# A change to a kernel

A Trainium2 kernel in Tile. Each change is traced through the code before it is run; then its result is given, and at the end why.

## The inputs

From the reference program:

~~~python
D_MODEL = 1024
BATCH = 1
SEQ = 512
DEPTH = 1
PLE_DIM = 256
HEAD_DIM = 64
BRANCH_WIDTH = D_MODEL // 2
N_BRANCHES = 3
NSA_HEADS = BRANCH_WIDTH // HEAD_DIM
NSA_KV_GROUPS = 2
NSA_HPG = NSA_HEADS // NSA_KV_GROUPS
NSA_KV_WIDTH = NSA_KV_GROUPS * HEAD_DIM
NSA_GATE_WIDTH = 3 * NSA_HEADS
CMP_BLOCK = 32
CMP_STRIDE = 16
CMP_HIDDEN = 2 * HEAD_DIM
SEL_BLOCK = 64
SEL_TOPK = 16
WINDOW = 512
Q_BLOCK = 128
SG_GROUPS = 8
SG_CHUNK = 128
RWKV_HEADS = BRANCH_WIDTH // HEAD_DIM
DECAY_LORA = 64
AAA_LORA = 64
RK_SHIFT_WIDTH = 3 * BRANCH_WIDTH + DECAY_LORA + AAA_LORA
IN_SIZES = (BRANCH_WIDTH, 6 * NSA_KV_WIDTH, NSA_GATE_WIDTH, BRANCH_WIDTH,
            BRANCH_WIDTH, BRANCH_WIDTH, BRANCH_WIDTH,
            RK_SHIFT_WIDTH, BRANCH_WIDTH, N_BRANCHES * D_MODEL)
N_IN = 7 * BRANCH_WIDTH + 6 * NSA_KV_WIDTH + NSA_GATE_WIDTH + RK_SHIFT_WIDTH + N_BRANCHES * D_MODEL
NORM_EPS = 1e-6
LN_EPS = 1e-5
GN_EPS = 64e-5
MASK_NEG = -1e30
FORCE_BONUS = 1e4
~~~

The reference program's inputs, by name, type and shape:

~~~text
x: float32 [1, 512, 1024]
p: float32 [1, 1, 512, 256]
norm_g: float32 [1, 1024]
w_in: float32 [1, 1024, 9112]
cmp_w1: float32 [1, 2, 32, 64, 128]
cmp_w2: float32 [1, 2, 128, 64]
cmp_pe: float32 [1, 2, 32, 64]
sg_ln_g: float32 [1, 512]
sg_ln_b: float32 [1, 512]
sg_w: float32 [1, 8, 128, 128]
sg_b: float32 [1, 8, 128]
rk_mu: float32 [1, 1664]
rk_w0: float32 [1, 512]
rk_w2: float32 [1, 64, 512]
rk_a0: float32 [1, 512]
rk_a2: float32 [1, 64, 512]
rk_kk: float32 [1, 8, 64]
rk_ka: float32 [1, 8, 64]
rk_rk: float32 [1, 8, 64]
rk_lnx_g: float32 [1, 512]
rk_lnx_b: float32 [1, 512]
w_branch: float32 [1, 3, 512, 1024]
w_o: float32 [1, 1024, 1024]
ple_norm_g: float32 [1, 1024]
w_ple_gate: float32 [1, 1024, 1024]
w_ple_proj: float32 [1, 256, 1024]
final_norm_g: float32 [1024]
~~~

## The kernel

This version passes the check below.

~~~python
import math
from contextlib import ExitStack
import concourse.bass as bass
import concourse.tile as tile
from concourse import mybir
from concourse.masks import make_identity
from concourse._compat import with_exitstack
F32 = mybir.dt.float32
R = mybir.dt.float32r
BF = mybir.dt.bfloat16
AF = mybir.ActivationFunctionType
OP = mybir.AluOpType
AX = mybir.AxisListType
PSUM = bass.MemoryType.PSUM
NEG = -1e30
WE, NR, NH, NL = 1024,2,3,3
C0 = math.exp(-0.5)
O_NQ, O_NKC, O_NVC, O_NKS, O_NVS, O_NKW, O_NVW = 0, 512, 640, 768, 896, 1024, 1152
O_NZ, O_SU, O_SV, O_SZ, O_RS, O_RZ, O_MG = 1304, 1816, 2328, 2840, 3352, 5016, 5528
def f(ap):
    return ap.bitcast(F32)
@with_exitstack
def hybrid_kernel(ctx, tc, x, p, norm_g, w_in, cmp_w1, cmp_w2, cmp_pe, sg_ln_g, sg_ln_b, sg_w, sg_b,
                  rk_mu, rk_w0, rk_w2, rk_a0, rk_a2, rk_kk, rk_ka, rk_rk, rk_lnx_g, rk_lnx_b,
                  w_branch, w_o, ple_norm_g, w_ple_gate, w_ple_proj, final_norm_g, out, dbg=None):
    nc = tc.nc
    V, S, G, PE, SY = nc.vector, nc.scalar, nc.gpsimd, nc.tensor, nc.sync
    x, p, w_in = x[0], p[0, 0], w_in[0]
    w_branch, w_o, w_pg, w_pp = w_branch[0], w_o[0], w_ple_gate[0], w_ple_proj[0]
    out = out[0]
    def dump(name, ap):
        if dbg is not None and name in dbg:
            SY.dma_start(dbg[name], ap)
    const = ctx.enter_context(tc.tile_pool(name="const", bufs=1))
    wp = ctx.enter_context(tc.tile_pool(name="wp", bufs=2))
    kp_ctx = ExitStack()
    keep = kp_ctx.enter_context(tc.tile_pool(name="keep", bufs=1))
    pmm = ctx.enter_context(tc.tile_pool(name="pmm", bufs=2, space=PSUM))
    def mm(o, a, b, start, stop, **kw):
        PE.matmul(o, a, b, start=start, stop=stop, **kw)
    ph_ = {"l": V}
    def wload(segs, nk):
        n = sum(s[2] for s in segs)
        m = nk * n
        raw = wp.tile([128, WE], F32, tag="wr", name="wr", bufs=NR)
        h = wp.tile([128, WE], R, tag="wh", name="wh", bufs=NH)
        l = wp.tile([128, WE], R, tag="wl", name="wl", bufs=NL)
        v = raw[:, :m].rearrange("p (k n) -> p k n", n=n)
        o = 0
        for w, c0, cn, k0 in segs:
            SY.dma_start(v[:, :, o:o + cn], w.rearrange("(k p) c -> p k c", p=128)[:, k0:k0 + nk, c0:c0 + cn])
            o += cn
        S.copy(h[:, :m], raw[:, :m])
        ph_["l"].tensor_tensor(l[:, :m], raw[:, :m], f(h[:, :m]), OP.subtract)
        return (h[:, :m].rearrange("p (k n) -> p k n", n=n), l[:, :m].rearrange("p (k n) -> p k n", n=n))
    def wparts(segs, nk):
        per = WE // sum(s[2] for s in segs)
        hs, ls = [], []
        for k0 in range(0, nk, per):
            kn = min(per, nk - k0)
            h, l = wload([(w, c0, cn, k0) for w, c0, cn in segs], kn)
            for k in range(kn):
                hs.append(h[:, k, :])
                ls.append(l[:, k, :])
        return hs, ls
    ident = const.tile([128, 128], F32, name="ident")
    make_identity(nc, ident)
    identb = const.tile([128, 128], BF, name="identb")
    V.tensor_copy(identb, ident)
    trib = const.tile([128, 128], BF, name="trib")
    G.memset(trib, 0.0)
    G.affine_select(out=trib, in_=trib, pattern=[[-1, 128]], compare_op=OP.is_ge, fill=NEG, base=0,
                    channel_multiplier=1)
    cmask = const.tile([128, 4, 32], F32, name="cmask")
    G.memset(cmask, 0.0)
    G.affine_select(out=cmask, in_=cmask, pattern=[[128, 4], [-16, 32]], compare_op=OP.is_ge, fill=NEG,
                    base=-31, channel_multiplier=1)
    rowm = const.tile([128, 1], F32, name="rowm")
    G.memset(rowm, 1.0)
    G.affine_select(out=rowm, in_=rowm, pattern=[[0, 1]], compare_op=OP.is_ge, fill=0.0, base=-31,
                    channel_multiplier=1)
    gmask = const.tile([128, 2, 64], F32, name="gmask")
    G.memset(gmask, 1.0)
    for r in (0, 64):
        for ar in range(2):
            G.affine_select(out=gmask[r:r + 64, ar, :], in_=gmask[r:r + 64, ar, :], pattern=[[1, 64]],
                            compare_op=OP.is_ge, fill=0.0, base=ar - 1, channel_multiplier=-1)
    smask = const.tile([128, 8, 64], F32, name="smask")
    G.memset(smask, 1.0)
    G.memset(smask[:, :, 0:1], 0.0)
    tri = const.tile([128, 128], F32, name="tri")
    G.memset(tri, 1.0)
    G.affine_select(out=tri, in_=tri, pattern=[[1, 128]], compare_op=OP.is_ge, fill=0.0, base=0,
                    channel_multiplier=-1)
    mhalf = const.tile([128, 32], F32, name="mhalf")
    G.memset(mhalf, -0.5)
    bones = const.tile([128, 128], F32, name="bones")
    G.memset(bones, 0.0)
    G.memset(bones[0:64, 0:64], 1.0)
    G.memset(bones[64:128, 64:128], 1.0)
    hind = const.tile([128, 4, 8], F32, name="hind")
    G.memset(hind, 0.0)
    for q in range(4):
        for e in range(2):
            G.memset(hind[e * 64:e * 64 + 64, q, 2 * q + e:2 * q + e + 1], 1.0)
    prow = const.tile([128, 128], F32, name="prow")
    G.memset(prow, 0.0)
    pcol = {}
    row = 0
    pls = []
    for nm, src in (("norm_g", norm_g), ("mu", rk_mu), ("w0", rk_w0), ("a0", rk_a0),
                    ("kk", rk_kk.rearrange("o h j -> o (h j)")), ("ka", rk_ka.rearrange("o h j -> o (h j)")),
                    ("rk", rk_rk.rearrange("o h j -> o (h j)")), ("lnx_g", rk_lnx_g), ("lnx_b", rk_lnx_b),
                    ("ple_g", ple_norm_g), ("sg_b", sg_b.rearrange("o g t -> o (g t)"))):
        n = src.shape[1] // 128
        pls.append((prow[row:row + n, :], src[0].rearrange("(a b) -> a b", b=128)))
        pcol[nm] = row
        row += n
    pcol["pe"] = row
    for kv in range(2):
        for lh in range(2):
            pls.append((prow[row + kv * 16:row + kv * 16 + 16, lh * 64:lh * 64 + 64],
                        cmp_pe[0, kv, lh * 16:lh * 16 + 16, :]))
    row += 32
    assert row <= 128
    def load_params():
        for o, i in pls:
            S.dma_start(o, i)
    par = const.tile([128, 128], F32, name="par")
    def pc(nm, i=0, n=1):
        return par[:, pcol[nm] + i:pcol[nm] + i + n]
    hp_ctx = ExitStack()
    hp = hp_ctx.enter_context(tc.tile_pool(name="hp", bufs=1, side="right"))
    hH = hp.tile([128, 8, 512], R, name="hH")
    hL = hp.tile([128, 8, 512], R, name="hL")
    def fm_block(c0, n, evac, w=None, srcH=None, srcL=None, nk=8, pool=None):
        hs, ls = wparts([(w_in if w is None else w, c0, n)], nk)
        sH, sL = (hH, hL) if srcH is None else (srcH, srcL)
        ps = pmm.tile([128, 512], F32, tag="mm", name="mm_ps")
        for k in range(nk):
            mm(ps[:n], hs[k], sH[:, k, :], k == 0, False)
            mm(ps[:n], hs[k], sL[:, k, :], False, False)
            mm(ps[:n], ls[k], sH[:, k, :], False, k == nk - 1)
        evac(ps)
    def tm_chunk(segs, srcH, srcL, nk, evac):
        n = sum(s[2] for s in segs)
        hs, ls = wparts(segs, nk)
        for t in range(4):
            ts = slice(t * 128, (t + 1) * 128)
            ps = pmm.tile([128, 512], F32, tag="mm", name="mm_ps")
            for k in range(nk):
                mm(ps[:, :n], srcH[:, k, ts], hs[k], k == 0, False)
                mm(ps[:, :n], srcH[:, k, ts], ls[k], False, False)
                mm(ps[:, :n], srcL[:, k, ts], hs[k], False, k == nk - 1)
            evac(t, ps)
    xp_ctx = ExitStack()
    xp = xp_ctx.enter_context(tc.tile_pool(name="xp", bufs=1))
    xps = xp_ctx.enter_context(tc.tile_pool(name="xps", bufs=2, space=PSUM))
    pt = xp.tile([128, 4, 256], F32, name="pt")
    SY.dma_start(pt, p.rearrange("(t q) d -> q t d", q=128))
    xs_ = xp.tile([128, 4, 1024], F32, name="xs_")
    ssx = xp.tile([128, 4], F32, name="ssx")
    rsx = xp.tile([128, 4], F32, name="rsx")
    for t in range(4):
        S.dma_start(xs_[:, t, :], x[t * 128:(t + 1) * 128, :])
    load_params()
    dr = {}
    for nm, w in (("su", 512), ("sv", 512), ("sz", 512), ("pp", 1024)):
        dr[nm] = tc.dram_tile([512, w], F32, name="dr_" + nm)
    pH = xp.tile([128, 2, 512], R, name="pH")
    pL = xp.tile([128, 2, 512], R, name="pL")
    for k in range(2):
        ps = xps.tile([128, 512], F32, tag="xt", name="pt_ps")
        for t in range(4):
            PE.transpose(ps[:, t * 128:(t + 1) * 128], pt[:, t, k * 128:(k + 1) * 128], ident)
        S.copy(pH[:, k, :], ps)
        V.tensor_tensor(pL[:, k, :], ps, f(pH[:, k, :]), OP.subtract)
    for cc in range(2):
        def ev_p(t, ps, cc=cc):
            st = xp.tile([128, 512], F32, tag="pst", name="pst", bufs=3)
            S.copy(st, ps)
            SY.dma_start(dr["pp"][t * 128:(t + 1) * 128, cc * 512:cc * 512 + 512], st)
        tm_chunk([(w_pp, cc * 512, 512)], pH, pL, 2, ev_p)
    pp_ps = xps.tile([128, 128], F32, tag="xt", name="par_ps")
    PE.transpose(pp_ps, prow, ident)
    V.tensor_copy(par, pp_ps)
    for t in range(4):
        ts = slice(t * 128, (t + 1) * 128)
        sqj = xp.tile([128, 1024], F32, tag="sqj", name="sqj", bufs=2)
        S.activation(sqj, xs_[:, t, :], AF.Square, accum_out=ssx[:, t:t + 1])
        V.tensor_scalar(rsx[:, t:t + 1], ssx[:, t:t + 1], 1.0 / 1024, 1e-6, op0=OP.mult, op1=OP.add)
        G.tensor_tensor(rsx[:, t:t + 1], rsx[:, t:t + 1], mhalf[:, 0:1], OP.pow)
        V.tensor_scalar(xs_[:, t, :], xs_[:, t, :], rsx[:, t:t + 1], None, op0=OP.mult)
        for a in range(2):
            ks = slice(4 * a, 4 * a + 4)
            ps = xps.tile([128, 4, 128], F32, tag="xt", name="xt_ps")
            for k in range(4):
                PE.transpose(ps[:, k, :], xs_[:, t, (4 * a + k) * 128:(4 * a + k + 1) * 128], ident)
            tg = xp.tile([128, 4, 128], F32, tag="tg", name="tg", bufs=2)
            V.tensor_tensor(tg, ps, pc("norm_g", 4 * a, 4).unsqueeze(2).to_broadcast([128, 4, 128]), OP.mult)
            S.copy(hH[:, ks, ts], tg)
            V.tensor_tensor(hL[:, ks, ts], tg, f(hH[:, ks, ts]), OP.subtract)
    xp_ctx.close()
    hw = const.tile([128, 3, 4], F32, name="hw")
    V.tensor_scalar(hw[:, 0, :], pc("w0", 0, 4), 0.5, None, op0=OP.mult)
    V.tensor_scalar(hw[:, 1, :], pc("a0", 0, 4), 0.5, None, op0=OP.mult)
    V.tensor_scalar(hw[:, 2, :], pc("ka", 0, 4), 0.5, None, op0=OP.mult)
    kam = const.tile([128, 4], F32, name="kam")
    V.tensor_scalar(kam, hw[:, 2, :], -1.0, 1.0, op0=OP.mult, op1=OP.add)
    nsaY = keep.tile([128, 4, 512], F32, name="nsaY")
    AR = keep.tile([128, 2, 4, 512], F32, name="AR")
    kt_, rt = AR[:, 0], AR[:, 1]
    vt = keep.tile([128, 4, 512], F32, name="vt")
    wla = keep.tile([128, 512], F32, name="wla")
    nsa_ctx = ExitStack()
    nsa = nsa_ctx.enter_context(tc.tile_pool(name="nsa", bufs=1))
    qst = nsa.tile([128, 4, 2, 512], R, name="qst")
    kst = [nsa.tile([128, 2, 2, 512], R, name=f"kst{b}") for b in range(2)]
    vst = nsa.tile([128, 4, 2, 2, 128], R, name="vst")
    kcst = nsa.tile([128, 2, 64], R, name="kcst")
    vcst = nsa.tile([32, 2, 128], R, name="vcst")
    gate = nsa.tile([128, 4, 24], F32, name="gate")
    cp_ctx = ExitStack()
    cpp = cp_ctx.enter_context(tc.tile_pool(name="cpp", bufs=1))
    cps = cp_ctx.enter_context(tc.tile_pool(name="cps", bufs=1, space=PSUM))
    kc2 = cpp.tile([128, 2, 2, 512], F32, name="kc2")
    def ev_v(t, ps):
        pv = ps[:, 0:256].rearrange("p (b g d) -> p b g d", b=2, g=2)
        S.copy(vst[:, t, :, :, 0:64], pv)
        V.tensor_tensor(vst[:, t, :, :, 64:128], pv, f(vst[:, t, :, :, 0:64]), OP.subtract)
        S.activation(gate[:, t, :], ps[:, 256:280], AF.Tanh, scale=0.5)
        V.tensor_scalar(gate[:, t, :], gate[:, t, :], 0.5, 0.5, op0=OP.mult, op1=OP.add)
    tm_chunk([(w_in, O_NVS, 128), (w_in, O_NVW, 152)], hH, hL, 8, ev_v)
    ph_["l"] = G
    for q in range(4):
        def ev_q(ps, q=q):
            S.activation(qst[0:64, q, 0, :], ps[0:64], AF.Copy, scale=0.125)
            S.activation(qst[64:128, q, 1, :], ps[64:128], AF.Copy, scale=0.125)
            V.scalar_tensor_tensor(qst[64:128, q, 0, :], ps[0:64], 0.125, f(qst[0:64, q, 0, :]),
                                   op0=OP.mult, op1=OP.subtract)
            V.scalar_tensor_tensor(qst[0:64, q, 1, :], ps[64:128], 0.125, f(qst[64:128, q, 1, :]),
                                   op0=OP.mult, op1=OP.subtract)
        fm_block(O_NQ + 128 * q, 128, ev_q)
    G.memset(kc2[64:128, :, :, 496:512], 0.0)
    for kv in range(2):
        def ev_c(ps, kv=kv):
            for g in range(2):
                S.copy(kc2[0:64, kv, g, :], ps[g * 64:g * 64 + 64, :])
                S.copy(kc2[64:128, kv, g, 0:496], ps[g * 64:g * 64 + 64, 16:512])
        fm_block(O_NKC + 128 * kv, 128, ev_c)
    for b in range(2):
        def ev_k(ps, b=b):
            K = kst[b]
            for g in range(2):
                a, o = (slice(0, 64), slice(64, 128)) if g == 0 else (slice(64, 128), slice(0, 64))
                S.copy(K[a, g, 0, :], ps[a])
                S.copy(K[o, g, 0, :], ps[a])
                V.tensor_tensor(K[a, g, 1, :], ps[a], f(K[a, g, 0, :]), OP.subtract)
                V.tensor_tensor(K[o, g, 1, :], ps[a], f(K[a, g, 0, :]), OP.subtract)
        fm_block((O_NKS, O_NKW)[b], 128, ev_k)
    w2t = cpp.tile([128, 2, 128], F32, name="w2t")
    for kv in range(2):
        for d in range(2):
            SY.dma_start(w2t[:, kv, d * 64:d * 64 + 64], cmp_w2[0, kv])
    for kv in range(2):
        w1t = cpp.tile([128, 16, 128], F32, tag="w1t", name="w1t")
        for lh in range(2):
            SY.dma_start(w1t[lh * 64:lh * 64 + 64], cmp_w1[0, kv, lh * 16:lh * 16 + 16].rearrange("l d h -> d l h"))
        blk = cpp.tile([128, 16, 64], F32, tag="blk", name="blk")
        src = kc2[:, kv].rearrange("p g (n l) -> p l (g n)", l=16)
        V.tensor_tensor(blk, src, pc("pe", kv * 16, 16).unsqueeze(2).to_broadcast([128, 16, 64]), OP.add)
        hid = cps.tile([128, 64], F32, tag="hid", name="hid")
        for l in range(16):
            mm(hid, w1t[:, l, :], blk[:, l, :], l == 0, l == 15)
        th = cpp.tile([128, 64], F32, tag="th", name="th")
        S.activation(th, hid, AF.Tanh, scale=0.5)
        sl = cpp.tile([128, 64], F32, tag="sl", name="sl")
        V.scalar_tensor_tensor(sl, th, 1.0, hid, op0=OP.add, op1=OP.mult)
        if kv == 0:
            pk = cps.tile([128, 64], F32, tag="pk", name="pk")
            mm(pk, w2t[:, 0, :], sl, True, True)
            S.activation(kcst[:, 0, :], pk, AF.Copy, scale=0.5)
            V.scalar_tensor_tensor(kcst[:, 1, :], pk, 0.5, f(kcst[:, 0, :]), op0=OP.mult, op1=OP.subtract)
        else:
            for g in range(2):
                pk = cps.tile([32, 64], F32, tag="pk", name="pk")
                mm(pk, sl[:, g * 32:g * 32 + 32], w2t[:, 1, 0:64], True, True)
                S.activation(vcst[:, g, 0:64], pk, AF.Copy, scale=0.5)
                V.scalar_tensor_tensor(vcst[:, g, 64:128], pk, 0.5, f(vcst[:, g, 0:64]),
                                       op0=OP.mult, op1=OP.subtract)
    cp_ctx.close()
    at_ctx = ExitStack()
    ap_ = at_ctx.enter_context(tc.tile_pool(name="att", bufs=2))
    aps = at_ctx.enter_context(tc.tile_pool(name="aps", bufs=1, space=PSUM))
    for i in range(4):
        isl = slice(i * 128, (i + 1) * 128)
        W = (i + 1) * 128
        sc = aps.tile([128, 8, 32], F32, tag="pt", name="sc_c", bufs=2)
        for h in range(8):
            g = h // 4
            mm(sc[:, h, :], qst[:, h // 2, h % 2, isl], kcst[:, 0, g * 32:g * 32 + 32], True, False)
            mm(sc[:, h, :], qst[:, h // 2, h % 2, isl], kcst[:, 1, g * 32:g * 32 + 32], False, True)
        pcm = ap_.tile([128, 8, 32], F32, tag="pcm", name="pcm")
        mx8 = ap_.tile([128, 8], F32, tag="mx8", name="mx8")
        sm8 = ap_.tile([128, 8], F32, tag="sm8", name="sm8")
        V.tensor_tensor(pcm, sc, cmask[:, i:i + 1, :].to_broadcast([128, 8, 32]), OP.add)
        V.tensor_reduce(mx8, pcm, axis=AX.X, op=OP.max)
        V.tensor_tensor(pcm, pcm, mx8.unsqueeze(2).to_broadcast([128, 8, 32]), OP.subtract)
        S.activation(pcm, pcm, AF.Exp)
        V.tensor_reduce(sm8, pcm, axis=AX.X, op=OP.add)
        V.reciprocal(sm8, sm8)
        gv = gate[:, i, :].rearrange("p (h b) -> p b h", b=3)
        if i == 0:
            V.scalar_tensor_tensor(sm8, sm8, rowm, gv[:, 0, :], op0=OP.mult, op1=OP.mult)
        else:
            V.tensor_tensor(sm8, sm8, gv[:, 0, :], OP.mult)
        V.tensor_tensor(pcm, pcm, sm8.unsqueeze(2).to_broadcast([128, 8, 32]), OP.mult)
        for g in range(2):
            o_ps = aps.tile([128, 512], F32, tag="o", name="o_ps", bufs=2)
            first = True
            for b in range(2):
                P = ap_.tile([128, 4, 512], F32, tag="P", name="P")
                mx = ap_.tile([128, 4], F32, tag="mx", name="mx")
                sm = ap_.tile([128, 4], F32, tag="sm", name="sm")
                for hh in range(4):
                    h = g * 4 + hh
                    s_ps = aps.tile([128, 512], F32, tag="s", name="s_ps", bufs=2)
                    qs = qst[:, h // 2, h % 2, isl]
                    mm(s_ps[:, :W], qs, kst[b][:, g, 0, :W], True, False)
                    mm(s_ps[:, :W], qs, kst[b][:, g, 1, :W], False, False)
                    mm(s_ps[:, i * 128:W], identb, trib, False, True)
                    V.tensor_reduce(mx[:, hh:hh + 1], s_ps[:, :W], axis=AX.X, op=OP.max, negate=True)
                    S.activation(P[:, hh, :W], s_ps[:, :W], AF.Exp, bias=mx[:, hh:hh + 1],
                                 accum_out=sm[:, hh:hh + 1])
                V.reciprocal(sm, sm)
                V.tensor_tensor(sm, sm, gv[:, 1 + b, g * 4:g * 4 + 4], OP.mult)
                for hh in range(4):
                    V.tensor_scalar(P[:, hh, :W], P[:, hh, :W], sm[:, hh:hh + 1], None, op0=OP.mult)
                for kt in range(i + 1):
                    p_ps = aps.tile([128, 512], F32, tag="pt", name="p_ps", bufs=2)
                    for hh in range(4):
                        PE.transpose(p_ps[:, hh * 128:hh * 128 + 128], P[:, hh, kt * 128:kt * 128 + 128], ident)
                    ph = ap_.tile([128, 512], R, tag="ph", name="ph", bufs=3)
                    pl = ap_.tile([128, 512], R, tag="pl", name="pl", bufs=3)
                    S.copy(ph, p_ps)
                    V.tensor_tensor(pl, p_ps, f(ph), OP.subtract)
                    mm(o_ps, vst[:, kt, b, g, :], ph, first, False)
                    first = False
                    mm(o_ps[0:64], vst[:, kt, b, g, 0:64], pl, False, False)
            p_ps = aps.tile([128, 512], F32, tag="pt", name="p_ps", bufs=2)
            for hh in range(4):
                PE.transpose(p_ps[0:32, hh * 128:hh * 128 + 128], pcm[:, g * 4 + hh, :], ident)
            ph = ap_.tile([128, 512], R, tag="ph", name="ph", bufs=3)
            pl = ap_.tile([128, 512], R, tag="pl", name="pl", bufs=3)
            S.copy(ph[0:32], p_ps[0:32])
            V.tensor_tensor(pl[0:32], p_ps[0:32], f(ph[0:32]), OP.subtract)
            mm(o_ps[0:64], vcst[:, g, 0:64], pl[0:32], False, False)
            mm(o_ps, vcst[:, g, :], ph[0:32], False, True)
            ot = ap_.tile([64, 512], F32, tag="ot", name="ot")
            S.copy(ot, o_ps[64:128])
            o4 = o_ps.rearrange("p (a e t) -> p a e t", a=2, e=2)
            t4 = ot.rearrange("p (a e t) -> p a e t", a=2, e=2)
            for e in range(2):
                V.tensor_tensor(nsaY[e * 64:e * 64 + 64, 2 * g:2 * g + 2, isl], o4[0:64, :, e, :], t4[:, :, e, :],
                                OP.add)
    at_ctx.close()
    nsa_ctx.close()
    dump("nsaY", nsaY)
    sh_ctx = ExitStack()
    shp = sh_ctx.enter_context(tc.tile_pool(name="shp", bufs=1, side="right"))
    Sb = [shp.tile([128, 513], F32, name=f"Sb{i}") for i in range(2)]
    for i in range(2):
        G.memset(Sb[i][:, 0:1], 0.0)
    for b in range(13):
        def ev_s(ps, b=b):
            sb = Sb[b % 2]
            S.copy(sb[:, 1:513], ps)
            d = shp.tile([128, 512], F32, tag="d", name="d", bufs=2)
            G.tensor_tensor(d, sb[:, 0:512], sb[:, 1:513], OP.subtract)
            o = (rt, kt_, vt)[b // 4][:, b % 4, :] if b < 12 else wla
            V.scalar_tensor_tensor(o, d, pc("mu", b), sb[:, 1:513], op0=OP.mult, op1=OP.add)
        fm_block(O_RS + 128 * b, 128, ev_s)
    sh_ctx.close()
    dump("rt", rt)
    dump("kt", kt_)
    dump("vt", vt)
    st_ctx = ExitStack()
    stp = st_ctx.enter_context(tc.tile_pool(name="stp", bufs=2))
    rk_ctx = ExitStack()
    rp = rk_ctx.enter_context(tc.tile_pool(name="rp", bufs=1))
    rps = rk_ctx.enter_context(tc.tile_pool(name="rps", bufs=1, space=PSUM))
    Gt = rp.tile([128, 2, 4, 8, 2, 64], F32, name="Gt")
    SV = rp.tile([128, 8, 2, 4, 64], F32, name="SV")
    BKt = rp.tile([128, 8, 4, 2, 64], F32, name="BKt")
    Dt = rp.tile([128, 4, 8], F32, name="Dt")
    G.memset(SV[0:64, 0, 0], 0.0)
    G.memset(SV[64:128, 0, 1], 0.0)
    pr_ctx = ExitStack()
    pr = pr_ctx.enter_context(tc.tile_pool(name="pr", bufs=1))
    w2s = pr.tile([128, 512], F32, name="w2s")
    SY.dma_start(w2s[0:64], rk_w2[0])
    SY.dma_start(w2s[64:128], rk_a2[0])
    S.activation(wla[0:64], wla[0:64], AF.Tanh)
    for t in range(4):
        ps = rps.tile([128, 4, 128], F32, tag="g", name="v_ps", bufs=2)
        for q in range(4):
            PE.transpose(ps[:, q, :], vt[:, q, t * 128:(t + 1) * 128], ident)
        for u in range(2):
            c = 2 * t + u
            S.copy(SV[64:128, c, 0], ps[u * 64:u * 64 + 64, :, 0:64])
            S.copy(SV[0:64, c, 1], ps[u * 64:u * 64 + 64, :, 64:128])
    ss_ps = rps.tile([128, 4, 8], F32, tag="g", name="ss_ps", bufs=2)
    sqs = []
    for q in range(4):
        sq = pr.tile([128, 512], F32, tag=("sig", "cum", "E2", "ta")[q], name="sq")
        S.activation(sq, kt_[:, q, :], AF.Square, scale=pc("kk", q))
        sqs.append(sq)
    for t in range(4):
        for q in range(4):
            mm(ss_ps[:, t, :], sqs[q][:, t * 128:(t + 1) * 128], hind[:, q, :], q == 0, q == 3)
    rin = pr.tile([128, 4, 8], F32, name="rin")
    V.tensor_scalar(rin, ss_ps, 1e-24, None, op0=OP.max)
    G.tensor_tensor(rin, rin, mhalf.rearrange("p (a b) -> p a b", b=8), OP.pow)
    hi = pr.tile([40, 4, 128], R, name="hi")
    rT = pr.tile([40, 512], R, name="rT")
    V.memset(f(hi), 0.0)
    V.memset(f(rT), 0.0)
    hi_ps = rps.tile([8, 4, 128], F32, tag="g", name="hi_ps", bufs=2)
    for q in range(4):
        PE.transpose(hi_ps[:, q, :], hind[:, q, :], ident)
    S.copy(hi[0:8], hi_ps)
    S.copy(hi[32:40], hi_ps)
    rT_ps = rps.tile([8, 512], F32, tag="g", name="rT_ps", bufs=2)
    for t in range(4):
        PE.transpose(rT_ps[:, t * 128:(t + 1) * 128], rin[:, t, :], ident)
    S.copy(rT[0:8], rT_ps)
    V.tensor_tensor(rT[32:40], rT_ps, f(rT[0:8]), OP.subtract)
    for q in range(4):
        def tl(nm, shape=(128, 512), bufs=1):
            return pr.tile(list(shape), F32, tag=nm, name=nm, bufs=bufs)
        zw = rps.tile([128, 512], F32, tag="g", name="zw", bufs=2)
        mm(zw, w2s[0:64, q * 128:(q + 1) * 128], wla[0:64], True, True)
        sig = tl("sig")
        S.activation(sig, zw, AF.Tanh, scale=0.5, bias=hw[:, 0, q:q + 1])
        V.tensor_scalar(sig, sig, 0.5, 0.5, op0=OP.mult, op1=OP.add)
        cum = tl("cum")
        V.tensor_tensor_scan(cum, smask.rearrange("p a b -> p (a b)"), sig, 0.0, op0=OP.mult, op1=OP.add)
        E1 = tl("E1", (128, 8, 65))
        G.memset(E1[:, :, 0:1], 1.0)
        cumv = cum.rearrange("p (c t) -> p c t", t=64)
        S.activation(E1[:, :, 1:65], cumv, AF.Exp, scale=-C0)
        E2 = tl("E2")
        S.activation(E2, cum, AF.Exp, scale=C0)
        G.tensor_copy(Dt[:, q, :], E1[:, :, 64])
        za = rps.tile([128, 512], F32, tag="g", name="za", bufs=2)
        mm(za, w2s[64:128, q * 128:(q + 1) * 128], wla[64:128], True, True)
        ta = tl("ta")
        S.activation(ta, za, AF.Tanh, scale=0.5, bias=hw[:, 1, q:q + 1])
        m1 = tl("m1")
        V.tensor_scalar(m1, ta, hw[:, 2, q:q + 1], kam[:, q:q + 1], op0=OP.mult, op1=OP.add)
        V.tensor_scalar(ta, ta, 0.5, 0.5, op0=OP.mult, op1=OP.add)
        ri = rps.tile([128, 512], F32, tag="g", name="ri", bufs=2)
        mm(ri, hi[:, q, :], rT, True, True)
        kkn = tl("kkn")
        V.scalar_tensor_tensor(kkn, kt_[:, q, :], pc("kk", q), ri, op0=OP.mult, op1=OP.mult)
        V.tensor_tensor(m1, kt_[:, q, :], m1, OP.mult)
        v3 = lambda a: a.rearrange("p (c t) -> p c t", t=64)
        V.scalar_tensor_tensor(v3(kt_[:, q, :]), v3(kkn), -1.0, E1[:, :, 0:64], op0=OP.mult, op1=OP.mult)
        G.tensor_tensor(kkn, kkn, ta, OP.mult)
        bk = pr.tile([128, 8, 3, 64], F32, tag="bk", name="bk")
        V.tensor_tensor(bk[:, :, 1, :], v3(m1), v3(E2), OP.mult)
        V.tensor_tensor(bk[:, :, 0, :], v3(kkn), v3(E2), OP.mult)
        S.copy(bk[64:128, :, 2, :], bk[64:128, :, 0, :])
        G.tensor_tensor(m1, rt[:, q, :], m1, OP.mult)
        V.tensor_tensor(v3(rt[:, q, :]), v3(rt[:, q, :]), E1[:, :, 1:65], OP.mult)
        bor = pr.tile([128, 128], F32, tag="bor", name="bor")
        V.tensor_scalar(bor, bones, pc("rk", q), None, op0=OP.mult)
        bo = rps.tile([128, 512], F32, tag="g", name="bo", bufs=2)
        mm(bo, bor, m1, True, True)
        V.tensor_tensor(vt[:, q, :], bo, vt[:, q, :], OP.mult)
        for e in range(2):
            r0 = e * 64
            for c0 in (0, 4):
                ps = rps.tile([128, 4, 2, 64], F32, tag="g", name="g_ps", bufs=2)
                for c in range(c0, c0 + 4):
                    cs = slice(c * 64, c * 64 + 64)
                    st = bk[r0:r0 + 64, c, e:e + 2, :].rearrange("p s t -> p (s t)")
                    mm(ps[:, c - c0], st, AR[r0:r0 + 64, :, q, cs], True, True)
                V.tensor_tensor(Gt[:, e, q, c0:c0 + 4], ps,
                                gmask.unsqueeze(1).to_broadcast([128, 4, 2, 64]), OP.mult)
        bkp = bk[:, :, 0:2, :]
        V.tensor_tensor(bkp, bkp, E1[:, :, 64:65].unsqueeze(3).to_broadcast([128, 8, 2, 64]), OP.mult)
        for c0 in (0, 4):
            ps = rps.tile([128, 4, 128], F32, tag="g", name="bk_ps", bufs=2)
            for c in range(c0, c0 + 4):
                PE.transpose(ps[:, c - c0, :], bkp[:, c].rearrange("p s t -> p (s t)"), ident)
            S.copy(BKt[:, c0:c0 + 4, q, 0, :], ps[:, :, 0:64])
            S.copy(BKt[0:64, c0:c0 + 4, q, 1, :], ps[64:128, :, 64:128])
            S.copy(BKt[64:128, c0:c0 + 4, q, 1, :], ps[0:64, :, 64:128])
    pr_ctx.close()
    dump("Gt", Gt)
    dump("BKt", BKt)
    ch_ctx = ExitStack()
    iv = ch_ctx.enter_context(tc.tile_pool(name="iv", bufs=1))
    Ml = iv.tile([128, 32, 32], F32, name="Ml")
    Xl = iv.tile([128, 32, 32], F32, name="Xl")
    tmp = iv.tile([128, 1024], F32, name="itmp")
    X11 = tmp.rearrange("p (a b) -> p a b", b=32)
    Tt = Ml
    XT = iv.tile([128, 32, 64], F32, name="XT")
    G.memset(XT, 0.0)
    def pview(Q):
        e, blk = Q // 2, Q % 2
        return Gt[32 * Q:32 * Q + 32, e, :, :, 0, 32 * blk:32 * blk + 32].rearrange("p q c t -> p t (q c)")
    for Q in range(4):
        V.transpose(Ml[32 * Q:32 * Q + 32], pview(Q))
    G.memset(Xl, 0.0)
    G.memset(Xl.rearrange("p a b -> p (a b)")[:, 0:1024:33], 1.0)
    for s in range(31):
        n, j = 31 - s, s + 1
        tv = tmp[:, :n * j].rearrange("p (a b) -> p a b", b=j)
        V.tensor_tensor(tv, Ml[:, s + 1:32, s:s + 1].to_broadcast([128, n, j]),
                        Xl[:, s:s + 1, 0:j].to_broadcast([128, n, j]), OP.mult)
        V.tensor_tensor(Xl[:, s + 1:32, 0:j], Xl[:, s + 1:32, 0:j], tv, OP.add)
    for Q in range(4):
        blk = Q % 2
        rs = slice(32 * Q, 32 * Q + 32)
        V.transpose(XT[rs, :, 32 * blk:32 * blk + 32].rearrange("p a t -> p t a"), Xl[rs])
        if blk == 0:
            V.transpose(X11[rs].rearrange("p a t -> p t a"), Xl[rs].rearrange("p t s -> p s t"))
    iv_ps = [rps.tile([128, 16, 32], F32, tag=f"y{a}", name="iv_ps") for a in range(2)]
    for e in range(2):
        a = slice(e * 64, e * 64 + 32)
        o = slice(e * 64 + 32, e * 64 + 64)
        for m in range(32):
            mm(iv_ps[m // 16][o, m % 16, :], Gt[a, e, m // 8, m % 8, 0, 32:64], X11[a, m, :], True, True)
        for w in range(2):
            (S.copy if e else V.tensor_copy)(Tt[o, 16 * w:16 * w + 16, :], iv_ps[w][o])
    for e in range(2):
        a = slice(e * 64, e * 64 + 32)
        o = slice(e * 64 + 32, e * 64 + 64)
        for m in range(32):
            mm(iv_ps[m // 16][a, m % 16, :], Tt[o, m, :], XT[o, m, 32:64], True, True)
        for w in range(2):
            (S.copy if e else V.tensor_copy)(XT[a, 16 * w:16 * w + 16, 32:64], iv_ps[w][a])
    for e in range(2):
        rs = slice(e * 64, e * 64 + 64)
        S.copy(Gt[rs, e, :, :, 0, :], kt_[rs].rearrange("p q (c t) -> p q c t", t=64))
    dump("XT", XT)
    own = [slice(0, 64), slice(64, 128)]
    for c in range(8):
        cs = slice(c * 64, c * 64 + 64)
        u = c % 2
        ur = slice(u * 64, u * 64 + 64)
        if u == 0:
            Yp = [rps.tile([128, 4, 64], F32, tag=f"y{e}", name="Yp") for e in range(2)]
        r_ps = rps.tile([128, 4, 64], F32, tag="ch", name="r_ps", bufs=2)
        for q in range(4):
            for e in range(2):
                mm(r_ps[own[e], q, :], Gt[:, e, q, c, 0, :], SV[:, c, e, q, :], True, True)
        for q in range(4):
            for e in range(2):
                mm(Yp[e][ur, q, :], rt[own[e], q, cs], SV[own[e], c, e, q, :], q == 0, False,
                   skip_group_check=True)
        if c < 7:
            ds = iv.tile([128, 4, 64], F32, tag="ds", name="ds", bufs=2)
            for e in range(2):
                G.tensor_tensor(ds[own[e]], SV[own[e], c, e],
                                Dt[own[e], :, c:c + 1].to_broadcast([64, 4, 64]), OP.mult)
        r_sb = iv.tile([128, 4, 64], F32, tag="r_sb", name="r_sb", bufs=2)
        S.copy(r_sb, r_ps)
        u_ps = rps.tile([128, 4, 64], F32, tag="ch", name="u_ps", bufs=2)
        for q in range(4):
            for e in range(2):
                mm(u_ps[own[e], q, :], XT[own[e], q * 8 + c, :], r_sb[own[e], q, :], True, True)
        V.tensor_copy(SV[own[0], c, 0], u_ps[own[0]])
        S.copy(SV[own[1], c, 1], u_ps[own[1]])
        if c < 7:
            s_ps = rps.tile([128, 4, 64], F32, tag="ch", name="st_ps", bufs=2)
            for q in range(4):
                for e in range(2):
                    mm(s_ps[own[e], q, :], BKt[:, c, q, e, :], SV[:, c, e, q, :], True, True)
            for e in range(2):
                V.tensor_tensor(SV[own[e], c + 1, e], ds[own[e]], s_ps[own[e]], OP.add)
        for q in range(4):
            for e in range(2):
                mm(Yp[e][ur, q, :], Gt[:, e, q, c, 1, :], SV[:, c, e, q, :], False, q == 3,
                   skip_group_check=True)
        if u == 1:
            t = c // 2
            ts = slice(t * 128, (t + 1) * 128)
            mu = iv.tile([128, 4, 2], F32, tag="mu", name="mu", bufs=2)
            yc = iv.tile([128, 4, 2, 64], F32, tag="yc", name="yc", bufs=2)
            for e in range(2):
                V.tensor_reduce(mu[:, :, e], Yp[e], axis=AX.X, op=OP.add)
            V.tensor_scalar(mu, mu, 1.0 / 64, None, op0=OP.mult)
            for e in range(2):
                V.tensor_tensor(yc[:, :, e, :], Yp[e], mu[:, :, e].unsqueeze(2).to_broadcast([128, 4, 64]),
                                OP.subtract)
            ysq = iv.tile([128, 4, 2, 64], F32, tag="ysq", name="ysq", bufs=1)
            S.activation(ysq, yc, AF.Square)
            va = iv.tile([128, 4, 2], F32, tag="va", name="va", bufs=2)
            V.tensor_reduce(va, ysq, axis=AX.X, op=OP.add)
            V.tensor_scalar(va, va, 1.0 / 64, 64e-5, op0=OP.mult, op1=OP.add)
            G.tensor_tensor(va, va, mhalf[:, 0:8].rearrange("p (a b) -> p a b", b=2), OP.pow)
            V.tensor_tensor(yc, yc, va.unsqueeze(3).to_broadcast([128, 4, 2, 64]), OP.mult)
            ps = rps.tile([128, 4, 128], F32, tag="g", name="yt_ps", bufs=2)
            for q in range(4):
                PE.transpose(ps[:, q, :], yc[:, q].rearrange("p e i -> p (e i)"), ident)
            for q in range(4):
                V.scalar_tensor_tensor(vt[:, q, ts], ps[:, q, :], pc("lnx_g", q), vt[:, q, ts],
                                       op0=OP.mult, op1=OP.add)
    ch_ctx.close()
    rk_ctx.close()
    dump("vt2", vt)
    for nm, off in (("su", O_SU), ("sv", O_SV), ("sz", O_SZ)):
        for hf in range(2):
            def ev_t(t, ps, nm=nm, hf=hf):
                st = stp.tile([128, 512], F32, tag="st", name="st")
                S.copy(st[:, 0:256], ps[:, 0:256])
                SY.dma_start(dr[nm][t * 128:(t + 1) * 128, hf * 256:hf * 256 + 256], st[:, 0:256])
            tm_chunk([(w_in, off + 256 * hf, 256)], hH, hL, 8, ev_t)
    for q in range(4):
        def ev_z(ps, q=q):
            st = stp.tile([128, 512], F32, tag="st", name="st")
            S.activation(st, ps, AF.Tanh, scale=0.5)
            V.scalar_tensor_tensor(st, st, 1.0, ps, op0=OP.add, op1=OP.mult)
            G.tensor_tensor(nsaY[:, q, :], nsaY[:, q, :], st, OP.mult)
        fm_block(O_NZ + 128 * q, 128, ev_z)
    st_ctx.close()
    ph_["l"] = V
    yp_ctx = ExitStack()
    yp = yp_ctx.enter_context(tc.tile_pool(name="yp", bufs=2, side="right"))
    mg_ctx = ExitStack()
    gp = mg_ctx.enter_context(tc.tile_pool(name="gp", bufs=2, side="right"))
    gps = mg_ctx.enter_context(tc.tile_pool(name="gps", bufs=2, space=PSUM))
    macc = gp.tile([128, 8, 512], F32, name="macc", bufs=1)
    def ytiles():
        return (yp.tile([128, 4, 512], R, tag="ysH", name="ysH"), yp.tile([128, 4, 512], R, tag="ysL", name="ysL"))
    def merge(b, yH, yL, fin):
        for m in range(8):
            sg = gp.tile([128, 512], F32, tag="sg", name="sg")
            fm_block(O_MG + b * 1024 + m * 128, 128, lambda ps: S.activation(sg, ps, AF.Sigmoid))
            hs, ls = wparts([(w_branch[b], m * 128, 128)], 4)
            ps = gps.tile([128, 512], F32, tag="br", name="br_ps")
            for k in range(4):
                mm(ps, hs[k], yH[:, k, :], k == 0, False)
                mm(ps, hs[k], yL[:, k, :], False, False)
                mm(ps, ls[k], yH[:, k, :], False, k == 3)
            if b == 0:
                V.tensor_tensor(macc[:, m, :], sg, ps, OP.mult)
            else:
                V.tensor_tensor(sg, sg, ps, OP.mult)
                G.tensor_tensor(macc[:, m, :], macc[:, m, :], sg, OP.add)
            fin(m)
    y0H, y0L = ytiles()
    for q in range(4):
        S.activation(y0H[:, q, :], nsaY[:, q, :], AF.Copy, scale=0.5)
        V.scalar_tensor_tensor(y0L[:, q, :], nsaY[:, q, :], 0.5, f(y0H[:, q, :]), op0=OP.mult, op1=OP.subtract)
    sg_ctx = ExitStack()
    sp = sg_ctx.enter_context(tc.tile_pool(name="sp", bufs=2))
    sps = sg_ctx.enter_context(tc.tile_pool(name="sps", bufs=2, space=PSUM))
    lng = sp.tile([128, 512], F32, tag="lng", name="lng", bufs=1)
    lnb = sp.tile([128, 512], F32, tag="lnb", name="lnb", bufs=1)
    SY.dma_start(lng, sg_ln_g.to_broadcast([128, 512]))
    SY.dma_start(lnb, sg_ln_b.to_broadcast([128, 512]))
    wsr = sp.tile([128, 8, 128], F32, tag="wsr", name="wsr", bufs=1)
    SY.dma_start(wsr, sg_w[0].rearrange("g t s -> t g s"))
    wsT = sp.tile([128, 8, 128], F32, tag="wsT", name="wsT", bufs=1)
    for a in range(2):
        ps = sps.tile([128, 4, 128], F32, tag="ps", name="ws_ps")
        for g in range(4):
            PE.transpose(ps[:, g, :], wsr[:, 4 * a + g, :], ident)
        V.tensor_tensor(wsT[:, 4 * a:4 * a + 4, :], ps, tri.unsqueeze(1).to_broadcast([128, 4, 128]), OP.mult)
    vn = sp.tile([128, 4, 512], F32, tag="vn", name="vn", bufs=1)
    us = sp.tile([128, 4, 512], F32, tag="us", name="us", bufs=1)
    mv = sp.tile([128, 4, 2], F32, tag="mv", name="mv", bufs=1)
    for t in range(4):
        rows = slice(t * 128, (t + 1) * 128)
        SY.dma_start(us[:, t, :], dr["su"][rows, :])
        SY.dma_start(vn[:, t, :], dr["sv"][rows, :])
        bs = sp.tile([128, 6], F32, tag="bs", name="bs")
        V.bn_stats(bs, vn[:, t, :])
        V.bn_aggr(mv[:, t, :], bs)
    rs4 = sp.tile([128, 4], F32, tag="rs4", name="rs4", bufs=1)
    V.tensor_scalar(rs4, mv[:, :, 1], 1e-5, None, op0=OP.add)
    G.tensor_tensor(rs4, rs4, mhalf[:, 0:4], OP.pow)
    for t in range(4):
        V.tensor_scalar(vn[:, t, :], vn[:, t, :], mv[:, t, 0:1], rs4[:, t:t + 1], op0=OP.subtract, op1=OP.mult)
        G.tensor_tensor(vn[:, t, :], vn[:, t, :], lng, OP.mult)
        V.tensor_tensor(vn[:, t, :], vn[:, t, :], lnb, OP.add)
    y1H, y1L = ytiles()
    for g in range(8):
        ps = sps.tile([128, 4, 64], F32, tag="ps", name="mx_ps")
        mm(ps, wsT[:, g, :], vn[:, :, g * 64:g * 64 + 64], True, True)
        V.scalar_tensor_tensor(us[:, :, g * 64:g * 64 + 64], ps, pc("sg_b", g), us[:, :, g * 64:g * 64 + 64],
                               op0=OP.add, op1=OP.mult)
    for t in range(4):
        rows = slice(t * 128, (t + 1) * 128)
        z = sp.tile([128, 512], F32, tag="z", name="z")
        SY.dma_start(z, dr["sz"][rows, :])
        zs = sp.tile([128, 512], F32, tag="zs", name="zs")
        S.activation(zs, z, AF.Sigmoid)
        G.tensor_tensor(zs, zs, z, OP.mult)
        V.tensor_tensor(us[:, t, :], us[:, t, :], zs, OP.mult)
    for q in range(4):
        ps = sps.tile([128, 512], F32, tag="ps", name="ut_ps")
        for t in range(4):
            PE.transpose(ps[:, t * 128:(t + 1) * 128], us[:, t, q * 128:(q + 1) * 128], ident)
        S.copy(y1H[:, q, :], ps)
        V.tensor_tensor(y1L[:, q, :], ps, f(y1H[:, q, :]), OP.subtract)
    sg_ctx.close()
    merge(0, y0H, y0L, lambda m: None)
    y2H, y2L = ytiles()
    for q in range(4):
        def ev_r(ps, q=q):
            zs = gp.tile([128, 512], F32, tag="sg", name="zs")
            S.activation(zs, ps, AF.Sigmoid)
            V.tensor_tensor(zs, zs, ps, OP.mult)
            V.scalar_tensor_tensor(vt[:, q, :], vt[:, q, :], pc("lnx_b", q), zs, op0=OP.add, op1=OP.mult)
            S.copy(y2H[:, q, :], vt[:, q, :])
            V.tensor_tensor(y2L[:, q, :], vt[:, q, :], f(y2H[:, q, :]), OP.subtract)
        fm_block(O_RZ + 128 * q, 128, ev_r)
    merge(1, y1H, y1L, lambda m: None)
    kp_ctx.close()
    mp = ctx.enter_context(tc.tile_pool(name="mp", bufs=1))
    mH = mp.tile([128, 8, 512], R, name="mH")
    mL = mp.tile([128, 8, 512], R, name="mL")
    ep = ctx.enter_context(tc.tile_pool(name="ep", bufs=1))
    x1 = ep.tile([128, 4, 1024], F32, name="x1")
    pp = ep.tile([128, 4, 1024], F32, name="pp")
    fg = ep.tile([128, 1024], F32, name="fg")
    for t in range(4):
        S.dma_start(x1[:, t, :], x[t * 128:(t + 1) * 128, :])
        S.dma_start(pp[:, t, :], dr["pp"][t * 128:(t + 1) * 128, :])
    S.dma_start(fg, final_norm_g.unsqueeze(0).to_broadcast([128, 1024]))
    def fin(m):
        S.copy(mH[:, m, :], macc[:, m, :])
        V.tensor_tensor(mL[:, m, :], macc[:, m, :], f(mH[:, m, :]), OP.subtract)
    merge(2, y2H, y2L, fin)
    mg_ctx.close()
    yp_ctx.close()
    hp_ctx.close()
    eps = ctx.enter_context(tc.tile_pool(name="eps", bufs=2, space=PSUM))
    e2 = ctx.enter_context(tc.tile_pool(name="e2", bufs=1, side="right"))
    for cc in range(4):
        def ev_o(t, ps, cc=cc):
            V.tensor_tensor(x1[:, t, cc * 256:cc * 256 + 256], ps[:, 0:256], x1[:, t, cc * 256:cc * 256 + 256],
                            OP.add)
        tm_chunk([(w_o, cc * 256, 256)], mH, mL, 8, ev_o)
    hT2 = e2.tile([128, 8, 512], R, name="hT2")
    lT2 = e2.tile([128, 8, 512], R, name="lT2")
    s1 = e2.tile([128, 4], F32, name="s1")
    s2 = e2.tile([128, 4, 4], F32, name="s2")
    s3 = e2.tile([128, 4], F32, name="s3")
    for t in range(4):
        ts = slice(t * 128, (t + 1) * 128)
        sqj = e2.tile([128, 1024], F32, tag="sqj", name="sqj")
        S.activation(sqj, x1[:, t, :], AF.Square, accum_out=s1[:, t:t + 1])
        V.tensor_scalar(s1[:, t:t + 1], s1[:, t:t + 1], 1.0 / 1024, 1e-6, op0=OP.mult, op1=OP.add)
        G.tensor_tensor(s1[:, t:t + 1], s1[:, t:t + 1], mhalf[:, 0:1], OP.pow)
        for a in range(2):
            ps = eps.tile([128, 4, 128], F32, tag="tp", name="x1_ps")
            for k in range(4):
                PE.transpose(ps[:, k, :], x1[:, t, (4 * a + k) * 128:(4 * a + k + 1) * 128], ident)
            tg = e2.tile([128, 4, 128], F32, tag="tg", name="tg", bufs=2)
            V.tensor_tensor(tg, ps, pc("ple_g", 4 * a, 4).unsqueeze(2).to_broadcast([128, 4, 128]), OP.mult)
            S.copy(hT2[:, 4 * a:4 * a + 4, ts], tg)
            V.tensor_tensor(lT2[:, 4 * a:4 * a + 4, ts], tg, f(hT2[:, 4 * a:4 * a + 4, ts]), OP.subtract)
    for cc in range(4):
        cs = slice(cc * 256, cc * 256 + 256)
        def ev_g(t, ps, cc=cc, cs=cs):
            gt = e2.tile([128, 256], F32, tag="gt", name="gt", bufs=2)
            S.activation(gt, ps[:, 0:256], AF.Sigmoid, scale=s1[:, t:t + 1])
            V.tensor_tensor(gt, gt, pp[:, t, cs], OP.mult)
            V.tensor_tensor(x1[:, t, cs], x1[:, t, cs], gt, OP.add)
            sq = e2.tile([128, 256], F32, tag="sq", name="sq", bufs=2)
            S.activation(sq, x1[:, t, cs], AF.Square, accum_out=s2[:, t, cc:cc + 1])
            if cc == 3:
                V.tensor_reduce(s3[:, t:t + 1], s2[:, t, :], axis=AX.X, op=OP.add)
                V.tensor_scalar(s3[:, t:t + 1], s3[:, t:t + 1], 1.0 / 1024, 1e-6, op0=OP.mult, op1=OP.add)
                G.tensor_tensor(s3[:, t:t + 1], s3[:, t:t + 1], mhalf[:, 0:1], OP.pow)
                V.scalar_tensor_tensor(x1[:, t, :], x1[:, t, :], s3[:, t:t + 1], fg, op0=OP.mult, op1=OP.mult)
                SY.dma_start(out[t * 128:(t + 1) * 128, :], x1[:, t, :])
        tm_chunk([(w_pg, cc * 256, 256)], hT2, lT2, 8, ev_g)
_INS = ['x', 'p', 'norm_g', 'w_in', 'cmp_w1', 'cmp_w2', 'cmp_pe', 'sg_ln_g', 'sg_ln_b', 'sg_w', 'sg_b',
        'rk_mu', 'rk_w0', 'rk_w2', 'rk_a0', 'rk_a2', 'rk_kk', 'rk_ka', 'rk_rk', 'rk_lnx_g', 'rk_lnx_b',
        'w_branch', 'w_o', 'ple_norm_g', 'w_ple_gate', 'w_ple_proj', 'final_norm_g']
_OUT_SHAPE = (1, 512, 1024)
def kernel(**inputs):
    import numpy as np
    import concourse.bacc as bacc
    from concourse.bass_utils import run_bass_kernel_spmd
    nc = bacc.Bacc("TRN2", target_bir_lowering=False, num_devices=1)
    arrays, args = {}, []
    for name in _INS:
        a = np.ascontiguousarray(inputs[name])
        arrays[f"in_{name}_dram"] = a
        args.append(nc.dram_tensor(f"in_{name}_dram", a.shape, mybir.dt.from_np(a.dtype),
                                   kind="ExternalInput").ap())
    args.append(nc.dram_tensor("out_0_dram", _OUT_SHAPE, F32, kind="ExternalOutput").ap())
    with tile.TileContext(nc) as tc:
        hybrid_kernel(tc, *args)
    r = run_bass_kernel_spmd(nc, [arrays], core_ids=[0])
    return r.results[0]["out_0_dram"]
~~~

## The check

Each version is built for the chip and then run in the instruction-level simulator with its race detector on. The run must end, and the outputs must be finite and agree with the reference within bounds. A version can fail by a data race, a semaphore race, a deadlock, NaN or inf, wrong values, a read of memory that it has not written, or a refusal by the build. The simulator fills memory that was never written with NaN and refuses most reads of bytes that still belong to an earlier tile. Tile gives a tile its slot at its first write; tiles of one tag take their slots in the order in which the code first writes them, while other ready work may be reordered; a deadlock over slots is found when the kernel is built.

## Change 1, to the kernel above

~~~diff
--- before.py
+++ after.py
@@ -13,7 +13,7 @@
 AX = mybir.AxisListType
 PSUM = bass.MemoryType.PSUM
 NEG = -1e30
-WE, NR, NH, NL = 1024,2,3,3
+WE, NR, NH, NL = 512,4,6,6
 C0 = math.exp(-0.5)
 O_NQ, O_NKC, O_NVC, O_NKS, O_NVS, O_NKW, O_NVW = 0, 512, 640, 768, 896, 1024, 1152
 O_NZ, O_SU, O_SV, O_SZ, O_RS, O_RZ, O_MG = 1304, 1816, 2328, 2840, 3352, 5016, 5528
~~~

### Trace

1. The diff has one hunk, one line: `WE, NR, NH, NL = 1024,2,3,3` becomes `512,4,6,6`.
   - `WE` is the column width of tags `wr`, `wh`, `wl` in pool `wp`, and the numerator of `per = WE // sum(...)` in `wparts`.
   - `NR`, `NH`, `NL` are the slot counts of those three tags.
   - No PSUM tile, mask or evacuation line changes.

2. Space. Before, a slot was 1024*4 = 4096 bytes per partition, and 2+3+3 = 8 slots made 32768 bytes. Now a slot is 2048 bytes, and 4+6+6 = 16 slots make 32768 bytes. The sum is the same, so `wp` raises no space question.

3. Does every chunk fit in a tile of 512 columns? `m = nk * n`, where `nk` is at most `per`.
   - n=512: per=1, m=512.
   - n=256: per=2, m=512.
   - n=128: per=4, m=512.
   - n=280: per = 512//280 = 1, m=280.

   No slice passes column 512, and no `per` is 0. `v[:, :, o:o + cn]` fills all n columns: for n=280 the segments are 128 and 152. Bounds and written bytes close.

4. Does the k indexing survive the finer split? `for k0 in range(0, nk, per)` passes `k0` in each segment, and the DMA takes `[:, k0:k0 + nk, c0:c0 + cn]` with the local `nk = kn`. `hs.append(h[:, k, :])` appends in ascending k. For n=128, nk=8, chunks cover k 0-3 and 4-7, so `hs[k]` still pairs with `sH[:, k, :]`. Values would be unchanged.

5. How many `wh` and `wl` tiles does one call hold at once? `wparts` returns only after all its `wload` calls, and the matmuls follow. Chunk counts by call:
   - `w_pp`, n=512, nk=2: 2 chunks (formerly 1).
   - `fm_block`, n=128, nk=8: 2 chunks (formerly 1).
   - `w_branch`, n=128, nk=4: 1 chunk.
   - n=256, nk=8 (`su`, `sv`, `sz`, `w_o`, `w_pg`): 4 chunks (formerly 2).
   - `tm_chunk([(w_in, O_NVS, 128), (w_in, O_NVW, 152)], hH, hL, 8, ev_v)`, n=280, nk=8: per=1, hence 8 chunks. Formerly 1024//280 = 3, giving chunks of 3, 3 and 2, exactly the old three slots.

   Eight chunks stand against `NH = NL = 6`.

6. Can an early `wh` tile be freed before the seventh is needed? `tm_chunk` runs `for t in range(4)` outside `for k in range(nk)`. `hs[0]` is read by `mm(ps[:, :n], srcH[:, k, ts], hs[k], k == 0, False)` at t=0,1,2,3, so its last reader is in t=3. `hs[6]` is written by `S.copy(h[:, :m], raw[:, :m])` in the seventh `wload`. With six slots it needs one held by a tile of this call, since `hs[0]` to `hs[5]` occupy all six even after the `w_pp` tiles are gone.

7. Could reordering rescue it by running t=3, k=0 ahead? The t=3 group writes a `pmm` tile of tag `mm`, with `bufs=2`. t=2 and t=3 need the slots of t=0 and t=1, and those are released after `evac(t, ps)`. `ev_v` for t=0 reads the finished sum, so it needs k=6 and k=7, that is `hs[6]` and `hs[7]`. The cycle is: `hs[6]` write → slot of one of `hs[0..5]` → that tile's t=3 matmul → PSUM slot of an earlier t → its evacuation → matmul with `hs[6]`. All five readers and writers are printed, so no schedule opens it. The same cycle stands for `wl`, whose `ls[k]` has the same loop.

8. Does `wr` add a second block? `raw` is read by `S.copy` and the subtract only, so four slots recycle once those run. The seventh chunk's raw load can proceed; its `h` cannot. No separate fault there.

9. Earlier and later users. The two `w_pp` calls come first: 2 chunks each in six slots, so the second call's tiles fit and the `mm` tiles drain through `ev_p`. The n=256 calls hold 4 of 6; the next call's first two may prefetch and the rest wait for tiles whose readers need only tiles already held, so there is no cycle. `fm_block` plus `w_branch` in `merge` use 2 and 1. Only the 280-column call exceeds the slots.

10. Weighing. Space, bounds and indexing close. The 8-against-6 shortage in the `ev_v` call is certain on every schedule, and nothing before it fails. Slots are assigned at first write and a slot cycle is detected at build time, so the forecast is a deadlock reported while the kernel is built.

Verdict before the run: it deadlocks (chance of passing: 2 in 100).

### Result

The version deadlocked.

~~~text
DeadlockException: Deadlock detected!
Tile wh_446 (needed by I-450, InstTensorCopy from kernel.py::53) is waiting for a slot of tag 'wh' (without tag= or offset=, a tile's tag is its name) of pool 'wp' (bufs=6); all of that tag's slots are held by wh_404, wh_411, wh_418, wh_425, wh_432, wh_439.
Tile wr_616 (needed by I-619, InstDMACopy from kernel.py::51) is waiting for a slot of tag 'wr' (without tag= or offset=, a tile's tag is its name) of pool 'wp' (bufs=4); all of that tag's slots are held by wr_445, wr_452, wr_575, wr_581.
Tile mm_ps_517 (needed by I-518, InstMatmult from kernel.py::40) is waiting for a slot of tag 'mm' of pool 'pmm' (bufs=2); all of that tag's slots are held by mm_ps_459, mm_ps_488.
Tile w1t_947 (needed by I-948, InstDMACopy from kernel.py::268) is waiting for a slot of tag 'w1t' (without tag= or offset=, a tile's tag is its name) of pool 'cpp' (bufs=1); all of that tag's slots are held by w1t_917.
If the tiles on a line above must be live at the same time, raise bufs= for their tag or give some of them another tag.
  line 802, in kernel: with tile.TileContext(nc) as tc:
~~~

## Trying a fix

Steps 5 to 7 found it: wh_446 is the seventh `wh` chunk of the 280-column call, behind wh_404 to wh_439; mm_ps_459 and mm_ps_488 are t=0 and t=1, and mm_ps_517 is t=2. Splitting that call by segment keeps both slot counts and bytes; raising NH and NL to 8 costs space.

~~~diff
--- before.py
+++ after.py
@@ -225,11 +225,13 @@
     cps = cp_ctx.enter_context(tc.tile_pool(name="cps", bufs=1, space=PSUM))
     kc2 = cpp.tile([128, 2, 2, 512], F32, name="kc2")
-    def ev_v(t, ps):
-        pv = ps[:, 0:256].rearrange("p (b g d) -> p b g d", b=2, g=2)
-        S.copy(vst[:, t, :, :, 0:64], pv)
-        V.tensor_tensor(vst[:, t, :, :, 64:128], pv, f(vst[:, t, :, :, 0:64]), OP.subtract)
-        S.activation(gate[:, t, :], ps[:, 256:280], AF.Tanh, scale=0.5)
-        V.tensor_scalar(gate[:, t, :], gate[:, t, :], 0.5, 0.5, op0=OP.mult, op1=OP.add)
-    tm_chunk([(w_in, O_NVS, 128), (w_in, O_NVW, 152)], hH, hL, 8, ev_v)
+    for b, (vo, vw) in enumerate(((O_NVS, 128), (O_NVW, 152))):
+        def ev_v(t, ps, b=b):
+            pv = ps[:, 0:128].rearrange("p (g d) -> p g d", g=2)
+            S.copy(vst[:, t, b, :, 0:64], pv)
+            V.tensor_tensor(vst[:, t, b, :, 64:128], pv, f(vst[:, t, b, :, 0:64]), OP.subtract)
+            if b == 1:
+                S.activation(gate[:, t, :], ps[:, 128:152], AF.Tanh, scale=0.5)
+                V.tensor_scalar(gate[:, t, :], gate[:, t, :], 0.5, 0.5, op0=OP.mult, op1=OP.add)
+        tm_chunk([(w_in, vo, vw)], hH, hL, 8, ev_v)
     ph_["l"] = G
     for q in range(4):
~~~

At 128 columns `per` is 4 and the call holds 2 chunks; at 152 columns `per` is 3 and it holds 3 chunks of at most 456 columns. Each count is below 6, and the largest elsewhere is 4. Every output column keeps its k order, and the gate columns move from 256:280 to 128:152 of the second call. The pool total stays at 32768 bytes. The remaining risk is a wrong view shape in `ev_v` or a hidden later fault; both look small. Chance of passing: 94 in 100.

The patched version passed the check.

The run confirms that the split call builds, ends and gives sound values at `WE` = 512 with six `wh` and six `wl` slots; the patched version was not run on a chip. The patch cures the fault for the check and keeps the whole change. It gives up the shared 280-column call: eight accumulations of 24 matmuls replace four. The code shows no other call above four chunks.

## Why change 1 failed

A tag has `bufs` slots, and a tile takes one at its first write. The section on the check gives this rule, and the message shows wh_446 waiting at the copy that would write it first. A call whose tiles are all read again in the last pass of an outer loop therefore needs a slot for every chunk, unless that pass can start its matmuls before the first pass has ended. Here it cannot, because the four passes share the two slots of `mm`. Before the change, 1024//280 = 3 gave chunks of 3, 3 and 2, exactly the three slots of `NH` and `NL`. After it, 512//280 = 1 gives eight chunks against six slots.

On a chip. The build stops while the instructions are being ordered, so no program exists and nothing reaches a chip.

The trace in hindsight. Steps 5 to 7 decided it, and they hold: the chunk count against the slots, the late readers, and the two `mm` slots. Step 7's parallel claim for `wl` is not named in the message; the seventh subtract reads the `h` that is never written, so it likely never came to its own wait. Step 8's view that `wr` has no fault of its own is borne out: the patched version passes with `NR` = 4 unchanged. It also settles step 4's claim that the finer chunking at `WE` = 512 gives sound values.

To carry over. When a chunk width that sets `per` is reduced, recompute the chunk count of every caller, including the odd width such as 280, and compare it with the slot count of tags whose tiles all stay live through an outer loop. An unchanged byte total says nothing about that count.
